# A change to a kernel

A Trainium2 kernel in Tile. Each change is traced through the code before it is run; then its result is given, and at the end why.

## The inputs

From the reference program:

~~~python
D_MODEL = 2048
BATCH = 1
SEQ = 256
DEPTH = 1
CTX_LEN = 256
GRID_W = 64
ATTN_HEADS = 8
ATTN_HEAD_DIM = 64
ATTN_VALUE_DIM = 2 * ATTN_HEAD_DIM
ATTN_WIDTH = ATTN_HEADS * ATTN_VALUE_DIM
QK_WIDTH = 2 * ATTN_HEADS * ATTN_HEAD_DIM
ROPE_THETA = 10000.0
Q_BLOCK = 128
POOL_WINDOWS = (2, 4, 8, 16)
POOL_GROUPS = len(POOL_WINDOWS)
POOL_WIDTH = D_MODEL // 2
POOL_GROUP_DIM = POOL_WIDTH // POOL_GROUPS
N_BRANCHES = 2
D_FF = 4 * D_MODEL
EPS = 1e-6
Q_OFF = 0
K_OFF = Q_OFF + QK_WIDTH
V_OFF = K_OFF + QK_WIDTH
P_OFF = V_OFF + ATTN_WIDTH
G_OFF = P_OFF + POOL_WIDTH
IN_WIDTH = G_OFF + N_BRANCHES * D_MODEL
kernel_name = "hybrid_diffattn_pool_dit_layer"
_drawn_inputs = setup_inputs
def setup_inputs(seed: int = 0) -> dict:
    key = jax.random.key(seed)
    ks = jax.random.split(key, 24)
    f32 = jnp.float32
    def nrm(k, shape, scale):
        return jax.random.normal(k, shape, f32) * scale
    return {
        "x": nrm(ks[0], (BATCH, SEQ, D_MODEL), 1.0),
        "c": nrm(ks[1], (BATCH, D_MODEL), 1.0),
        "ctx": nrm(ks[2], (BATCH, CTX_LEN, D_MODEL), 1.0),
        "c_ctx": nrm(ks[3], (D_MODEL,), 1.0),
        "w_mod": nrm(ks[4], (DEPTH, D_MODEL, 6 * D_MODEL), D_MODEL ** -0.5),
        "b_mod": nrm(ks[5], (DEPTH, 6 * D_MODEL), 0.02),
        "norm_attn_w": 1.0 + nrm(ks[6], (DEPTH, D_MODEL), 0.1),
        "w_in": nrm(ks[7], (DEPTH, D_MODEL, IN_WIDTH), D_MODEL ** -0.5),
        "q_norm_w": 1.0 + nrm(ks[8], (DEPTH, ATTN_HEAD_DIM), 0.1),
        "k_norm_w": 1.0 + nrm(ks[9], (DEPTH, ATTN_HEAD_DIM), 0.1),
        "lambda_q1": nrm(ks[10], (DEPTH, ATTN_HEAD_DIM), 0.1),
        "lambda_k1": nrm(ks[11], (DEPTH, ATTN_HEAD_DIM), 0.1),
        "lambda_q2": nrm(ks[12], (DEPTH, ATTN_HEAD_DIM), 0.1),
        "lambda_k2": nrm(ks[13], (DEPTH, ATTN_HEAD_DIM), 0.1),
        "subln_w": 1.0 + nrm(ks[14], (DEPTH, ATTN_VALUE_DIM), 0.1),
        "pool_w": nrm(ks[15], (DEPTH, POOL_GROUPS, POOL_GROUP_DIM, POOL_GROUP_DIM), POOL_GROUP_DIM ** -0.5),
        "pool_scale": 1.0 + nrm(ks[16], (DEPTH, POOL_WIDTH), 0.1),
        "w_a_up": nrm(ks[17], (DEPTH, ATTN_WIDTH, D_MODEL), ATTN_WIDTH ** -0.5),
        "w_b_up": nrm(ks[18], (DEPTH, POOL_WIDTH, D_MODEL), POOL_WIDTH ** -0.5),
        "w_o": nrm(ks[19], (DEPTH, D_MODEL, D_MODEL), D_MODEL ** -0.5),
        "norm_mlp_w": 1.0 + nrm(ks[20], (DEPTH, D_MODEL), 0.1),
        "w_ff1": nrm(ks[21], (DEPTH, D_MODEL, D_FF), D_MODEL ** -0.5),
        "w_ff2": nrm(ks[22], (DEPTH, D_FF, D_MODEL), D_FF ** -0.5),
    }
def setup_inputs(seed=0):
    import zlib
    import numpy as np
    out = dict(_drawn_inputs(seed))
    spreads = {}
    factors = {'q_norm_w': 4.508,
     'k_norm_w': 3.719,
     'lambda_q1': 200.0,
     'lambda_q2': 158.096,
     'lambda_k2': 8.0}
    for name, (base, spread) in spreads.items():
        noise = np.random.default_rng([zlib.crc32(name.encode()), seed]).standard_normal(out[name].shape)
        drawn = base * np.exp(spread * noise) if base else spread * noise
        out[name] = __import__('jax').numpy.asarray(drawn.astype(out[name].dtype))
    for name, factor in factors.items():
        out[name] = (out[name] * factor).astype(out[name].dtype)
    return out
~~~

## The kernel

This version passes the check below. Lines that stand in the diff are not repeated here, as marked.

~~~python
# ... lines 1 to 5 stand in the diff
from concourse import mybir
from concourse._compat import with_exitstack
F32 = mybir.dt.float32
F32R = mybir.dt.float32r
AF = mybir.ActivationFunctionType
ALU = mybir.AluOpType
AX = mybir.AxisListType
P = 128
D = 2048
KT = D // P
T = 256
NH = 8
EPS = 1e-6
LAM0 = 0.8 - 0.6 * math.exp(0.0)
SQ_MAX = 3.39e38
SUM_MAX = 3.385e38
WINDOWS = (2, 4, 8, 16)
PRM = {}
_o = 0
for _n, _w in (("ident", 128), ("c", 16), ("cc", 16), ("bsa", 16), ("bca", 16), ("nw", 16),
               ("pscale", 8), ("subln", 1), ("edge", 60)):
    PRM[_n] = (_o, _o + _w)
    _o += _w
PRM_W = _o
PRQ = {}
_o = 0
for _n, _w in (("cos", 128), ("sin", 128), ("wq", 64), ("wk", 64), ("lq1", 64), ("lk1", 64),
               ("lq2", 64), ("lk2", 64)):
    PRQ[_n] = (_o, _o + _w)
    _o += _w
PRQ_W = _o
@with_exitstack
def layer(ctx: ExitStack, tc, a, out):
    nc = tc.nc
    pool = ctx.enter_context(tc.tile_pool(name="sb", bufs=1))
    psum = ctx.enter_context(tc.tile_pool(name="ps", bufs=8, space=bass.MemoryType.PSUM))
    act, vec, pe, gp = nc.scalar, nc.vector, nc.tensor, nc.gpsimd
    def bank(name):
        return psum.tile([P, 512], F32, tag="ps", name=name)
    def work(name, shape=None, dt=F32):
        return pool.tile(shape or [P, 512], dt, tag="w2", name=name, bufs=7)
    def s16(name, shape, dt=F32):
        return pool.tile(shape, dt, tag="s16", name=name, bufs=7)
    def s8(name, shape, dt=F32):
        return pool.tile(shape, dt, tag="s8", name=name, bufs=2)
    def small(name, n):
        return pool.tile([P, n], F32, tag="sm", name=name, bufs=12)
    def pairtile(name):
# ... lines 54 to 74 stand in the diff
        vec.tensor_sub(lo, src, hi.bitcast(F32))
    def mm3(o, l_hi, l_lo, r_hi, r_lo, start, stop):
# ... lines 77 to 85 stand in the diff
        vec.scalar_tensor_tensor(t, y, -0.5, y, ALU.mult, ALU.mult)
        vec.tensor_mul(t, t, v)
        vec.scalar_tensor_tensor(y, t, 1.5, y, ALU.add, ALU.mult)
        return y
    prm = pool.tile([P, PRM_W], F32, tag="prm", name="prm")
    prq = s8("prq", [P, PRQ_W])
# ... lines 92 to 100 stand in the diff
        return prm[:, lo:hi]
    def pq(name):
        lo, hi = PRQ[name]
        return prq[:, lo:hi]
    ident = pr("ident")
    ones = pool.tile([P, P], F32, tag="ones", name="ones")
    vec.memset(ones, 1.0)
    ebias = pool.tile([P, 1], F32, tag="ebias", name="ebias")
# ... lines 109 to 115 stand in the diff
    vec.memset(cv.bitcast(F32), 0.0)
    silk = sil.rearrange("p a k -> p k a")
    act.copy(cv[:, :, 0:2], silk)
    vec.tensor_sub(cv[:, :, 2:4], silk, cv[:, :, 0:2].bitcast(F32))
    b1 = small("b1", 16)
    vec.tensor_scalar(b1, pr("bca"), 1.0, None, ALU.add)
    tabs = pool.tile([P, 4, 2, 64], F32, tag="tabs", name="tabs")
    wkt = pool.tile([P, 64], F32, tag="wkt", name="wkt")
    vec.tensor_copy(wkt, pq("wk"))
    for i, w in enumerate(("wq", "wk")):
        wv = pq(w)
        for t in range(2):
            vec.tensor_mul(tabs[:, 2 * i, t, :], pq("cos")[:, t * 64:t * 64 + 64], wv)
            so = tabs[:, 2 * i + 1, t, :].rearrange("p (a b f) -> p a b f", a=2, b=2)
            si = pq("sin")[:, t * 64:t * 64 + 64].rearrange("p (a b f) -> p a b f", a=2, b=2)
            wr = wv.rearrange("p (a b f) -> p a b f", a=2, b=2)
            for b in range(2):
                vec.tensor_mul(so[:, :, b, :], si[:, :, b, :], wr[:, :, 1 - b, :])
    lm = work("lm", [P, 2, 64])
    lam2 = small("lam2", 2)
    for i in range(2):
        vec.tensor_mul(lm[:, i, :], pq(f"lq{i + 1}"), pq(f"lk{i + 1}"))
    vec.reduce_sum(lam2, lm, axis=AX.X)
    act.activation(lam2, lam2, AF.Exp)
    nlam = pool.tile([P, 1], F32, tag="nlam", name="nlam")
    vec.tensor_sub(nlam, lam2[:, 1:2], lam2[:, 0:1])
# ... lines 142 to 180 stand in the diff
        ms = small("ms", 16)
        act.copy(ms, pt[:, 0:16])
        m3 = ms.rearrange("p (i c) -> p i c", c=4)
        col = small("col", 8)
        c3 = col.rearrange("p (i c) -> p i c", c=2)
        vec.tensor_add(c3, m3[:, :, 0:2], m3[:, :, 2:4])
        ks = slice(2 * j, 2 * j + 2)
        vec.tensor_add(c3[:, 0:2, :], c3[:, 0:2, :], b1[:, ks].unsqueeze(2).broadcast_to([P, 2, 2]))
# ... lines 189 to 194 stand in the diff
                                  ALU.mult, ALU.add)
            k8 = (2 * j) % 8
            ht = h[j // 4]
            split(ht[:, 0, k8:k8 + 2, :], ht[:, 1, k8:k8 + 2, :], hw)
    def tokens(nt):
        return [(hL, 0), (hL, 1), (hC, 0), (hC, 1)][:nt]
# ... lines 201 to 216 stand in the diff
        act.activation(sq, ps, AF.Square)
        ss = small("qss", 8)
        vec.reduce_sum(ss, sq.rearrange("p (h d) -> p h d", d=64), axis=AX.X)
        vec.tensor_scalar(ss, ss, 1.0 / 64, EPS, ALU.mult, ALU.add)
        r = rsq(ss, 8)
        r3 = raw.rearrange("p (h d) -> p h d", d=64)
        vec.tensor_mul(r3, r3, r.unsqueeze(2).broadcast_to([P, 8, 64]))
        m1 = work("qm1")
        m3 = m1.rearrange("p (h d) -> p h d", d=64)
        if tt < 2:
            vec.tensor_mul(m3, r3, tabs[:, tab, tt, :].unsqueeze(1).broadcast_to([P, 8, 64]))
            m2 = work("qm2")
            for ax in range(2):
                for b in range(2):
                    o = ax * 32 + b * 16
                    i = ax * 32 + (1 - b) * 16
                    vec.tensor_mul(m2.rearrange("p (h d) -> p h d", d=64)[:, :, o:o + 16], r3[:, :, i:i + 16],
                                   tabs[:, tab + 1, tt, o:o + 16].unsqueeze(1).broadcast_to([P, 8, 16]))
# ... lines 235 to 259 stand in the diff
        for name in ("ga", "cm", "sm", "gm"):
            if name == "ga":
                dst, off = ga_bc, 0
            elif name == "gm":
                mods["gm"] = s8("gm_bc", [P, D])
                dst, off = mods["gm"], 0
            else:
                if "sb" not in mods:
                    mods["sb"] = s16("sb", [P, 2, D])
                dst, off = (mods["sb"][:, 0, :], 0) if name == "cm" else (mods["sb"][:, 1, :], 0)
            for half in range(2):
                acc = pool.tile([P, 1024], F32, tag="macc", name="macc", bufs=2)
                gp.memset(acc, 0.0)
                nc.gpsimd.dma_start(acc[0:1, :], a["b_" + name][half])
                for k in range(KT):
                    raw = raw_chunk(a["w_" + name][half, k])
                    vec.scalar_tensor_tensor(acc, raw, sil[:, 0, k:k + 1], acc, ALU.mult, ALU.add)
                    yield
                for q in range(2):
                    ps = bank("late")
                    pe.matmul(ps, ones, acc[:, q * 512:q * 512 + 512], start=True, stop=True)
                    o = dst[:, half * 1024 + q * 512:half * 1024 + q * 512 + 512]
                    if name == "cm":
                        wr = work("nmw")
                        nc.gpsimd.dma_start(wr, a["nmw"][2 * half + q])
                        vec.scalar_tensor_tensor(o, ps, 1.0, wr, ALU.add, ALU.mult)
                    else:
                        act.copy(o, ps)
    late[0] = late_gen()
# ... lines 289 to 307 stand in the diff
    def scores(h, qt):
        pp, mx, sm = [], small("mx", 2), small("sm2", 2)
        bs = []
        for p in range(2):
            ps = bank("sc")
            sl = slice(64 * p, 64 * p + 64)
            pe.matmul(ps, qT[sl, h, qt * P:qt * P + P], kT[sl, h, :], start=True, stop=True)
            vec.reduce_max(mx[:, p:p + 1], ps, axis=AX.X)
            bs.append(ps)
        vec.tensor_scalar(mx, mx, -0.125, None, ALU.mult)
        for p in range(2):
            e = work("e")
            act.activation(e, bs[p], AF.Exp, bias=mx[:, p:p + 1], scale=0.125, accum_out=sm[:, p:p + 1])
            pp.append(e)
        r = small("rs", 2)
        vec.reciprocal(r, sm)
        vec.tensor_mul(r[:, 1:2], r[:, 1:2], nlam)
        vec.tensor_scalar(pp[1], pp[1], r[:, 1:2], None, ALU.mult)
        vec.scalar_tensor_tensor(pp[0], pp[0], r[:, 0:1], pp[1], ALU.mult, ALU.add)
        return pp[0]
    def a_transpose(h, qt, at):
        if qt == 0:
            aTs[h] = pool.tile([P, 4, T], F32, tag="aT", name="aT", bufs=2)
        pt = bank("aTp")
        for i in range(4):
            pe.transpose(pt[:, i * P:i * P + P], at[:, i * P:i * P + P], ident)
        act.copy(aTs[h][:, :, qt * P:qt * P + P], pt.rearrange("p (i t) -> p i t", t=P))
    def av(h):
        if h % 2 == 0:
            ob[h // 2] = bank("ob")
        ps = ob[h // 2]
        for kc in range(4):
            pe.matmul(ps[:, (h % 2) * T:(h % 2) * T + T], v[:, kc, h * P:h * P + P], aTs[h][:, kc, :],
                      start=(kc == 0), stop=(kc == 3))
        if h % 2 == 1:
            osb = work("osb")
            act.copy(osb, ps)
# ... lines 345 to 360 stand in the diff
        for u in units + [None]:
            cur = scores(*u) if u else None
            if prev is not None:
                (h, qt), at = prev
                a_transpose(h, qt, at)
# ... lines 366 to 390 stand in the diff
            s0 = 8 - w // 2
            n1 = w // 2 - 1
            e0 = PRM["edge"][0] + sum(x - 1 for x in WINDOWS[:g]) * 2
            for i in range(2):
                src, oth = work("za", [P, T + 16]), work("zb", [P, T + 16])
                gp.memset(src[:, 0:8], 0.0)
                gp.memset(src[:, T + 8:T + 16], 0.0)
                gp.tensor_copy(src[:, 8:T + 8], u[:, i, :])
                step, n = 1, T + 16
                while step < w:
                    n -= step
                    gp.tensor_add(oth[:, 0:n], src[:, 0:n], src[:, step:step + n])
                    src, oth = oth, src
                    step *= 2
                vec.tensor_mul(src[:, s0:s0 + w // 2], src[:, s0:s0 + w // 2], prm[:, e0:e0 + w // 2])
                if n1:
                    vec.tensor_mul(src[:, s0 + T - n1:s0 + T], src[:, s0 + T - n1:s0 + T],
                                   prm[:, e0 + w // 2:e0 + w // 2 + n1])
                vec.scalar_tensor_tensor(d[:, i * T:i * T + T], src[:, s0:s0 + T], 1.0 / w, u[:, i, :],
                                         ALU.mult, ALU.subtract)
# ... lines 411 to 505 stand in the diff
            vec.scalar_tensor_tensor(yt[:, t, fs], yt[:, t, fs], r2[:, t:t + 1], mods["sb"][:, 1, fs], ALU.mult, ALU.add)
            for kk in range(2):
                pe.transpose(pt[:, kk * T + t * P:kk * T + t * P + P],
                             yt[:, t, kp * T + kk * P:kp * T + kk * P + P], ident)
        k8 = (2 * kp) % 8
        ht = h2[kp // 4]
        split(ht[:, 0, k8:k8 + 2, :], ht[:, 1, k8:k8 + 2, :], pt.rearrange("p (a t) -> p a t", t=T))
    acc = s16("acc", [P, 2, D])
    acts = {}
# ... lines 515 to 521 stand in the diff
                mm3(o, hi[:, sl], lo[:, sl], act_slice(h2, k, 0), act_slice(h2, k, 1),
                    k == 0 and f % 2 == 0, k == KT - 1 and f % 2 == 1)
        at = pairtile("act")
        acts[b] = at
        for i in range(4):
            r = work("relu")
            act.activation(r, bs[i], AF.Relu)
            sq = work("rsq2")
            gp.tensor_mul(sq, r, r)
            split(at[:, 0, 2 * i:2 * i + 2, :], at[:, 1, 2 * i:2 * i + 2, :], sq.rearrange("p (a t) -> p a t", t=T))
    def ff2(b):
# ... lines 533 to 539 stand in the diff
                if b == 0:
                    act.copy(acc[:, t, gs], bs[t])
                elif b < 7:
                    vec.tensor_add(acc[:, t, gs], bs[t], acc[:, t, gs])
                else:
                    o = work("o")
                    vec.tensor_mul(o, bs[t], mods["gm"][:, gs])
                    vec.tensor_add(o, o, acc[:, t, gs])
                    nc.sync.dma_start(out[t * P:t * P + P, gs], o)
    ff1(0)
    for b in range(8):
        if b < 7:
            ff1(b + 1)
        else:
            for g in range(4):
                gs = slice(g * 512, g * 512 + 512)
                for t in range(2):
                    gp.tensor_mul(acc[:, t, gs], acc[:, t, gs], mods["gm"][:, gs])
                    gp.tensor_add(acc[:, t, gs], acc[:, t, gs], x1[:, t, gs])
        ff2(b)
def _xs(w):
    k, n = w.shape
    return w.reshape(k // 256, 2, P, n // 512, 512).transpose(3, 0, 2, 1, 4).reshape(n // 512, k // 256, P, 1024)
def _ws(w):
    k, n = w.shape
    return w.reshape(k // 1024, 8, P, n // P, P).transpose(3, 0, 2, 1, 4).reshape(n // P, k // 1024, P, 1024)
def _ko(w):
    k, n = w.shape
    return w.reshape(k // P, P, n // 1024, 1024).transpose(2, 0, 1, 3)
def _cols(v):
    return v.reshape(-1, P).T
def _layout(inp):
    f = {k: np.asarray(v) for k, v in inp.items()}
    m = {}
    def put(name, arr):
# ... lines 575 to 581 stand in the diff
        put("w_" + n, wm[:, chunk[n]].reshape(4, 4, P, 8, 256).transpose(3, 0, 2, 1, 4).reshape(8, 4, P, 1024))
    for n in ("ga", "cm", "sm", "gm"):
        put("w_" + n, _ko(wm[:, chunk[n]]))
        put("b_" + n, bm[chunk[n]].reshape(2, 1, 1024))
    put("nmw", np.broadcast_to(f["norm_mlp_w"][0].reshape(4, 1, 512), (4, P, 512)))
    wi = f["w_in"][0]
    put("w_q", _xs(wi[:, 0:1024]))
    put("w_k", _xs(wi[:, 1024:2048]))
    put("w_v", _xs(wi[:, 2048:3072]))
# ... lines 591 to 597 stand in the diff
    put("w_ff1", _ko(f["w_ff1"][0]))
    w2 = f["w_ff2"][0].reshape(8, 1024, D)
    put("w_ff2", np.stack([_xs(w2[b]) for b in range(8)]))
    edge = []
    t = np.arange(T)
    for w in WINDOWS:
        cnt = np.clip(t + w // 2, 0, T) - np.clip(t - w // 2, 0, T)
        e = np.float32(w) / cnt.astype(np.float32)
        ee = np.concatenate([e[:w // 2], e[T - (w // 2 - 1):] if w > 2 else e[:0]])
        edge.append(np.concatenate([ee, np.zeros(2 * (w - 1) - len(ee), np.float32)]))
    edge = np.concatenate(edge)
    pc = {"ident": np.eye(P, dtype=np.float32), "c": _cols(f["c"][0]), "cc": _cols(f["c_ctx"]),
          "bsa": _cols(bm[chunk["sa"]]), "bca": _cols(bm[chunk["ca"]]), "nw": _cols(f["norm_attn_w"][0]),
          "pscale": _cols(f["pool_scale"][0]), "subln": f["subln_w"][0][:, None],
          "edge": np.broadcast_to(edge, (P, len(edge)))}
    prm = np.zeros((P, PRM_W), np.float32)
    for n, v in pc.items():
        lo = PRM[n][0]
        prm[:, lo:lo + v.shape[1]] = v
    m["prm"] = prm
    inv = (np.float32(10000.0) ** (-np.arange(0, 32, 2, dtype=np.float32) / np.float32(32))).astype(np.float32)
    row = (t // 64).astype(np.float32)[:, None] * inv[None]
    col = (t % 64).astype(np.float32)[:, None] * inv[None]
    cos = np.concatenate([np.cos(row), np.cos(row), np.cos(col), np.cos(col)], 1)
    sin = np.concatenate([-np.sin(row), np.sin(row), -np.sin(col), np.sin(col)], 1)
    pc = {"cos": cos.reshape(2, P, 64).transpose(1, 0, 2).reshape(P, 128),
          "sin": sin.reshape(2, P, 64).transpose(1, 0, 2).reshape(P, 128),
          "wq": f["q_norm_w"], "wk": f["k_norm_w"], "lq1": f["lambda_q1"], "lk1": f["lambda_k1"],
          "lq2": f["lambda_q2"], "lk2": f["lambda_k2"]}
    prq = np.zeros((P, PRQ_W), np.float32)
    for n, v in pc.items():
        lo, hi = PRQ[n]
        prq[:, lo:hi] = np.broadcast_to(v, (P, hi - lo))
    m["prq"] = prq
    return m
def kernel(**inputs):
    import concourse.bacc as bacc
    from concourse.bass_utils import run_bass_kernel_spmd
    arrays = _layout(inputs)
    nc = bacc.Bacc("TRN2", target_bir_lowering=False, num_devices=1)
    aps = {n: nc.dram_tensor(f"in_{n}_dram", v.shape, mybir.dt.from_np(v.dtype), kind="ExternalInput").ap()
           for n, v in arrays.items()}
    out = nc.dram_tensor("out_0_dram", (T, D), F32, kind="ExternalOutput").ap()
    with tile.TileContext(nc) as tc:
        layer(tc, aps, out)
    r = run_bass_kernel_spmd(nc, [{f"in_{n}_dram": v for n, v in arrays.items()}], core_ids=[0])
    return r.results[0]["out_0_dram"].reshape(1, T, D)
~~~

## The check

Each version is built for the chip and then run in the instruction-level simulator with its race detector on. The run must end, and the outputs must be finite and agree with the reference within bounds. A version can fail by a data race, a semaphore race, a deadlock, NaN or inf, wrong values, a read of memory that it has not written, or a refusal by the build. The simulator fills memory that was never written with NaN and refuses most reads of bytes that still belong to an earlier tile. Tile gives a tile its slot at its first write; tiles of one tag take their slots in the order in which the code first writes them, while other ready work may be reordered; a deadlock over slots is found when the kernel is built.

## Change 1, to the kernel above

~~~diff
--- before.py
+++ after.py
@@ -1,5 +1,5 @@
 import math
-from contextlib import ExitStack
+from contextlib import ExitStack, nullcontext
 import numpy as np
 import concourse.bass as bass
 import concourse.tile as tile
@@ -54,21 +54,109 @@
         return s16(name, [P, 2, 8, T], F32R)
     late = [None]
     credit = [0.0]
-    def raw_chunk(src):
-        raw = pool.tile([P, 1024], F32, tag="raw", name="raw", bufs=5)
+    waiting = []
+    def later(n, fn):
+        waiting.append([n, fn])
+    def tick():
+        for w in waiting:
+            w[0] -= 1
+        while waiting:
+            due = [w for w in waiting if w[0] <= 0]
+            if not due:
+                break
+            waiting.remove(due[0])
+            due[0][1]()
+    def flush():
+        while waiting:
+            waiting.pop(0)[1]()
+    def raw_chunk(src, n=1024):
+        raw = pool.tile([P, n], F32, tag="raw", name="raw", bufs=5)
         nc.sync.dma_start(raw, src)
         return raw
-    def wchunk(src, rate=0.0):
-        raw = raw_chunk(src)
-        hi = pool.tile([P, 1024], F32R, tag="whi", name="whi", bufs=3)
-        lo = pool.tile([P, 1024], F32R, tag="wlo", name="wlo", bufs=3)
+    stream = []
+    def plan(name, *idx, rate=0.0):
+        stream.append(((name,) + idx, rate))
+    for m in range(9):
+        for i in range(8 if m < 8 else 0):
+            plan("w_ca" if i < 4 else "w_sa", m, i % 4)
+            if i == 0 and m > 1:
+                plan("w_q", 0, m - 2)
+            if i == 2 and m > 0:
+                plan("w_k", 0, m - 1)
+        if m == 0:
+            for i in range(4):
+                plan("cT", i)
+    for n, ch in (("w_q", 6), ("w_k", 7), ("w_q", 7)):
+        plan(n, 0, ch)
+    for n, g, rate in (("w_v", 0, 0.5), ("w_q", 1, 0.75), ("w_k", 1, 0.75), ("w_v", 1, 0.25)):
+        for ch in range(8):
+            plan(n, g, ch, rate=rate)
+    for g in range(4):
+        for i in range(4):
+            plan("w_p", 2 * g + i // 2, i % 2, rate=0.25)
+        if g > 0:
+            plan("pool_w", g - 1)
+    for fp in range(8):
+        for n in ("w_ga_in", "w_gb_in"):
+            for i in range(4):
+                plan(n, 2 * fp + i // 2, i % 2, rate=0.6)
+            if fp == 0 and n == "w_ga_in":
+                plan("pool_w", 3)
+        for n in ("w_b", "w_a"):
+            for i in range(2):
+                plan(n, 2 * fp + i, 0, rate=0.6)
+    for g in range(4):
+        for ch in range(8):
+            plan("w_o", g, ch, rate=0.6)
+            if g == 0:
+                plan("x", ch // 4, ch % 4)
+    for b in range(9):
+        for k in range(KT if b < 8 else 0):
+            plan("w_ff1", b, k, rate=0.25)
+        for g in range(4 if b > 0 else 0):
+            for ch in range(4):
+                plan("w_ff2", b - 1, g, ch, rate=0.25)
+    AHEAD = 2
+    x1s = []
+    def x1_tile():
+        if not x1s:
+            x1s.append(s16("x1", [P, 2, D]))
+        return x1s[0]
+    loaded = []
+    done = [0]
+    def load_next():
+        key, rate = stream[len(loaded)]
+        src = a[key[0]]
+        for i in key[1:]:
+            src = src[i]
+        if key[0] in ("cT", "x"):
+            dst = cT[:, 4 * key[1]:4 * key[1] + 4, :] if key[0] == "cT" else x1_tile()[:, key[1], key[2] * 512:key[2] * 512 + 512]
+            nc.sync.dma_start(dst, src)
+            loaded.append((key, None, None))
+            return
+        n = src.shape[-1]
+        raw = raw_chunk(src, n)
+        hi = pool.tile([P, n], F32R, tag="whi", name="whi", bufs=3)
+        lo = pool.tile([P, n], F32R, tag="wlo", name="wlo", bufs=3)
         act.copy(hi, raw)
         vec.tensor_sub(lo, raw, hi.bitcast(F32))
+        loaded.append((key, hi, lo))
         credit[0] += rate
         while credit[0] >= 1.0:
             credit[0] -= 1.0
             if late[0] is not None:
                 next(late[0], None)
+    def wchunk(*key):
+        while len(loaded) < min(done[0] + 1 + AHEAD, len(stream)) or loaded[done[0]][1] is None:
+            if loaded and done[0] < len(loaded) and loaded[done[0]][1] is None:
+                done[0] += 1
+                continue
+            load_next()
+        got, hi, lo = loaded[done[0]]
+        assert got == key, (got, key)
+        loaded[done[0]] = None
+        done[0] += 1
+        tick()
         return hi, lo
     def split(hi, lo, src):
         act.copy(hi, src)
@@ -77,9 +165,9 @@
         pe.matmul(o, l_hi, r_hi, start=start, stop=False)
         pe.matmul(o, l_hi, r_lo, start=False, stop=False)
         pe.matmul(o, l_lo, r_hi, start=False, stop=stop)
-    def rsq(v, n):
+    def rsq(v, n, tag=None):
         mk = (lambda nm: small(nm, n)) if n <= 16 else (lambda nm: work(nm, [P, n]))
-        y = mk("rq_y")
+        y = pool.tile([P, n], F32, tag=tag, name=tag, bufs=2) if tag else mk("rq_y")
         act.activation(y, v, AF.Ln, scale=2.0 ** -64)
         act.activation(y, y, AF.Exp, scale=-0.5, bias=ebias)
         t = mk("rq_t")
@@ -92,9 +180,8 @@
     nc.sync.dma_start(prm, a["prm"])
     xT = s16("xT", [P, KT, T])
     cT = s16("cT", [P, KT, T])
-    for dst, src in ((xT, a["xT"]), (cT, a["cT"])):
-        for i in range(4):
-            nc.sync.dma_start(dst[:, 4 * i:4 * i + 4, :], src[i])
+    for i in range(4):
+        nc.sync.dma_start(xT[:, 4 * i:4 * i + 4, :], a["xT"][i])
     nc.scalar.dma_start(prq, a["prq"])
     def pr(name):
         lo, hi = PRM[name]
@@ -109,7 +196,7 @@
     vec.memset(ebias, -32.0 * math.log(2.0))
     sg = small("sg", 32)
     act.activation(sg, prm[:, PRM["c"][0]:PRM["cc"][1]], AF.Sigmoid)
-    ls = nc.scalar.preload_act_table_set("natural_log_exp_and_others")
+    tc.keep_in_program_order(act.preload_act_table_set("natural_log_exp_and_others"))
     sil = pool.tile([P, 2, KT], F32, tag="sil", name="sil")
     vec.tensor_mul(sil.rearrange("p a k -> p (a k)"), sg, prm[:, PRM["c"][0]:PRM["cc"][1]])
     cv = s8("cv", [P, KT, P], F32R)
@@ -142,39 +229,25 @@
     vec.tensor_scalar(nlam, nlam, -LAM0, None, ALU.add)
     sub8 = pool.tile([P, 1], F32, tag="sub8", name="sub8")
     vec.tensor_scalar(sub8, pr("subln"), 1.0 - LAM0, None, ALU.mult)
-    for src in (xT, cT):
-        sb = bank("ssq")
-        for i in range(8):
-            sq = work("sq")
-            act.activation(sq, src[:, 2 * i:2 * i + 2, :].rearrange("p a t -> p (a t)"), AF.Square)
-            pe.matmul(sb, ones, sq, start=(i == 0), stop=(i == 7))
-        v = work("v", [P, T])
-        act.copy(v, sb[:, 0:T])
-        vec.tensor_add(v, v, sb[:, T:2 * T])
-        vec.tensor_scalar(v, v, 1.0 / D, EPS, ALU.mult, ALU.add)
-        r = rsq(v, T)
-        for i in range(8):
-            vec.tensor_mul(src[:, 2 * i:2 * i + 2, :], src[:, 2 * i:2 * i + 2, :],
-                           r.unsqueeze(1).broadcast_to([P, 2, T]))
     hL = [pairtile(f"hL{i}") for i in range(2)]
     hC = [pairtile(f"hC{i}") for i in range(2)]
     def act_slice(tiles, k, part):
         return tiles[k // 8][:, part, k % 8, :]
     def tok(tiles, k, part, t):
         return tiles[k // 8][:, part, k % 8, t * P:t * P + P]
-    def mod_step(j):
-        ps = bank("mod")
-        for s, w in enumerate(("w_ca", "w_sa")):
-            for ch in range(4):
-                hi, lo = wchunk(a[w][j, ch])
-                for kk in range(4):
-                    k = 4 * ch + kk
-                    sl = slice(kk * 256, kk * 256 + 256)
-                    o = ps[:, s * 256:s * 256 + 256]
-                    pe.matmul(o, cv[:, k, :], hi[:, sl], start=(k == 0), stop=False)
-                    pe.matmul(o, cv[:, k, :], lo[:, sl], start=False, stop=(k == 15))
+    def mod_chunk(m, i, ps):
+        hi, lo = wchunk("w_ca" if i < 4 else "w_sa", m, i % 4)
+        o = ps[:, i // 4 * 256:i // 4 * 256 + 256]
+        for kk in range(4):
+            k = 4 * (i % 4) + kk
+            sl = slice(kk * 256, kk * 256 + 256)
+            pe.matmul(o, cv[:, k, :], hi[:, sl], start=(k == 0), stop=False)
+            pe.matmul(o, cv[:, k, :], lo[:, sl], start=False, stop=(k == 15))
+    def mod_rows(ps):
         rows = work("rows", [4, 512])
         act.copy(rows, ps[0:4, :])
+        return rows
+    def mod_columns(j, rows, rC):
         pt = bank("modT")
         for i in range(4):
             pe.transpose(pt[:, 4 * i:4 * i + 4], rows[:, i * P:i * P + P], ident[0:4, 0:4])
@@ -189,6 +262,8 @@
         vec.tensor_mul(c3[:, 0:2, :], c3[:, 0:2, :], pr("nw")[:, ks].unsqueeze(2).broadcast_to([P, 2, 2]))
         vec.tensor_add(c3[:, 2:4, :], c3[:, 2:4, :], pr("bsa")[:, ks].unsqueeze(2).broadcast_to([P, 2, 2]))
         for t, (src, h) in enumerate(((xT, hL), (cT, hC))):
+            if t == 1:
+                normalize(cT, rC, j)
             hw = work("hw", [P, 2, T])
             for kk in range(2):
                 vec.tensor_scalar(hw[:, kk, :], src[:, 2 * j + kk, :], c3[:, kk, t:t + 1], c3[:, 2 + kk, t:t + 1],
@@ -201,16 +276,16 @@
     def xmm(banks, toks, k, hi, lo, sl, first, last):
         for ps, (h, t) in zip(banks, toks):
             mm3(ps, tok(h, k, 0, t), tok(h, k, 1, t), hi[:, sl], lo[:, sl], first, last)
-    def xstat(w, banks, toks, nk=8, rate=0.0):
+    def xstat(w, banks, toks, nk=8):
         for ch in range(nk):
-            hi, lo = wchunk(w[ch], rate)
+            hi, lo = wchunk(*w, ch)
             for kk in range(2):
                 k = 2 * ch + kk
                 xmm(banks, toks, k, hi, lo, slice(kk * 512, kk * 512 + 512), k == 0, k == 2 * nk - 1)
-            yield
+            yield len(banks)
     qT = s8("qT", [P, NH, T])
     kT = s16("kT", [P, NH, 2 * T])
-    def qk_evac(ps, tt, g, dest, tab):
+    def qk_evac(ps, tt, g, dest, tab, wait):
         raw = work("qraw")
         act.copy(raw, ps)
         sq = work("qsq")
@@ -235,25 +310,74 @@
             gp.tensor_add(m1, m1, m2)
         else:
             vec.tensor_mul(m3, r3, wkt.unsqueeze(1).broadcast_to([P, 8, 64]))
-        pt = bank("qkT")
-        for i in range(4):
-            pe.transpose(pt[:, i * P:i * P + P], m1[:, i * P:i * P + P], ident)
-        act.copy(dest[:, 4 * g:4 * g + 4, tt * P:tt * P + P], pt.rearrange("p (i t) -> p i t", t=P))
-    kb = [bank(f"k0_{t}") for t in range(4)]
-    qb = [bank(f"q0_{t}") for t in range(2)]
-    mod_step(0)
-    for j in range(8):
-        if j < 7:
-            mod_step(j + 1)
-        for w, bs in ((a["w_k"][0], kb), (a["w_q"][0], qb)):
-            hi, lo = wchunk(w[j])
-            for kk in range(2):
-                k = 2 * j + kk
-                xmm(bs, tokens(len(bs)), k, hi, lo, slice(kk * 512, kk * 512 + 512), k == 0, k == KT - 1)
+        def turn():
+            pt = bank("qkT")
+            for i in range(4):
+                pe.transpose(pt[:, i * P:i * P + P], m1[:, i * P:i * P + P], ident)
+            act.copy(dest[:, 4 * g:4 * g + 4, tt * P:tt * P + P], pt.rearrange("p (i t) -> p i t", t=P))
+        later(wait, turn)
+    def norm_rows(src):
+        sb = bank("ssq")
+        for i in range(8):
+            sq = work("sq")
+            act.activation(sq, src[:, 2 * i:2 * i + 2, :].rearrange("p a t -> p (a t)"), AF.Square)
+            pe.matmul(sb, ones, sq, start=(i == 0), stop=(i == 7))
+        v = work("v", [P, T])
+        act.copy(v, sb[:, 0:T])
+        vec.tensor_add(v, v, sb[:, T:2 * T])
+        vec.tensor_scalar(v, v, 1.0 / D, EPS, ALU.mult, ALU.add)
+        return rsq(v, T, "aT")
+    def normalize(src, r, i):
+        vec.tensor_mul(src[:, 2 * i:2 * i + 2, :], src[:, 2 * i:2 * i + 2, :], r.unsqueeze(1).broadcast_to([P, 2, T]))
+    rL = norm_rows(xT)
+    for i in range(8):
+        normalize(xT, rL, i)
+    ps = bank("mod")
+    for i in range(8):
+        mod_chunk(0, i, ps)
+    rows = mod_rows(ps)
+    while len(loaded) < 12:
+        load_next()
+    rC = norm_rows(cT)
+    def first_group(w, bs, j):
+        hi, lo = wchunk(w, 0, j)
+        for kk in range(2):
+            k = 2 * j + kk
+            for t, at in enumerate(tokens(len(bs))):
+                xmm([bs[t]], [at], k, hi, lo, slice(kk * 512, kk * 512 + 512), k == 0, k == KT - 1)
+                yield
+    def steps(g, n):
+        for _ in range(n):
+            next(g)
+    kb, qb = [], []
+    for m in range(1, 8):
+        ps = bank("mod")
+        for i in range(8):
+            mod_chunk(m, i, ps)
+            if i == 0:
+                if m == 2:
+                    qb = [bank(f"q0_{t}") for t in range(2)]
+                if m > 1:
+                    gq = first_group("w_q", qb, m - 2)
+                    steps(gq, 2)
+                mod_columns(m - 1, rows, rC)
+            elif i == 1:
+                if m > 1:
+                    steps(gq, 2)
+            else:
+                if i == 2:
+                    kb = kb or [bank(f"k0_{t}") for t in range(4)]
+                    gk = first_group("w_k", kb, m - 1)
+                steps(gk, 1 if i < 6 else 2)
+        rows = mod_rows(ps)
+    mod_columns(7, rows, rC)
+    steps(first_group("w_q", qb, 6), 4)
+    steps(first_group("w_k", kb, 7), 8)
+    steps(first_group("w_q", qb, 7), 4)
     for t in range(4):
-        qk_evac(kb[t], t, 0, kT, 2)
+        qk_evac(kb[t], t, 0, kT, 2, 2 + t)
     for t in range(2):
-        qk_evac(qb[t], t, 0, qT, 0)
+        qk_evac(qb[t], t, 0, qT, 0, 6 + t)
     ga_bc = s8("ga_bc", [P, D])
     mods = {}
     def late_gen():
@@ -289,19 +413,20 @@
     v = s16("v", [P, 4, 1024])
     def v_group(g):
         bs = [bank(f"v{g}_{t}") for t in range(4)]
-        yield from xstat(a["w_v"][g], bs, tokens(4), rate=1.0)
+        yield from xstat(("w_v", g), bs, tokens(4))
         for t in range(4):
             act.copy(v[:, t, g * 512:g * 512 + 512], bs[t])
     def k_group(g):
         bs = [bank(f"k{g}_{t}") for t in range(4)]
-        yield from xstat(a["w_k"][g], bs, tokens(4), rate=1.0)
+        yield from xstat(("w_k", g), bs, tokens(4))
         for t in range(4):
-            qk_evac(bs[t], t, g, kT, 2)
+            qk_evac(bs[t], t, g, kT, 2, 2 + t)
     def q_group(g):
         bs = [bank(f"q{g}_{t}") for t in range(2)]
-        yield from xstat(a["w_q"][g], bs, tokens(2), rate=0.5)
+        for _ in xstat(("w_q", g), bs, tokens(2)):
+            yield 0
         for t in range(2):
-            qk_evac(bs[t], t, g, qT, 0)
+            qk_evac(bs[t], t, g, qT, 0, 2 + t)
     oT = pairtile("oT")
     aTs = {}
     ob = {}
@@ -345,16 +470,18 @@
             sq = work("osq")
             act.activation(sq, ps, AF.Square)
             vec.tensor_scalar(sq, sq, SQ_MAX, None, ALU.min)
-            sp = bank("osum")
-            pe.matmul(sp, ones, sq, start=True, stop=True)
-            vv = work("ov")
-            vec.tensor_scalar(vv, sp, SUM_MAX, 1.0 / P, ALU.min, ALU.mult)
-            vec.tensor_scalar(vv, vv, EPS, None, ALU.add)
-            r = rsq(vv, 512)
-            vec.scalar_tensor_tensor(r, sp, SUM_MAX, r, ALU.is_lt, ALU.mult)
-            vec.scalar_tensor_tensor(osb, osb, sub8, r, ALU.mult, ALU.mult)
-            o2 = osb.rearrange("p (a t) -> p a t", t=T)
-            split(oT[:, 0, h - 1:h + 1, :], oT[:, 1, h - 1:h + 1, :], o2)
+            def norm():
+                sp = bank("osum")
+                pe.matmul(sp, ones, sq, start=True, stop=True)
+                vv = work("ov")
+                vec.tensor_scalar(vv, sp, SUM_MAX, 1.0 / P, ALU.min, ALU.mult)
+                vec.tensor_scalar(vv, vv, EPS, None, ALU.add)
+                r = rsq(vv, 512)
+                vec.scalar_tensor_tensor(r, sp, SUM_MAX, r, ALU.is_lt, ALU.mult)
+                vec.scalar_tensor_tensor(osb, osb, sub8, r, ALU.mult, ALU.mult)
+                o2 = osb.rearrange("p (a t) -> p a t", t=T)
+                split(oT[:, 0, h - 1:h + 1, :], oT[:, 1, h - 1:h + 1, :], o2)
+            later(4, norm)
     def attention(h0, h1):
         units = [(h, qt) for h in range(h0, h1) for qt in range(2)]
         prev = None
@@ -366,25 +493,27 @@
                 if qt == 1 and h > h0:
                     av(h - 1)
             if u is None:
+                yield
                 av(h1 - 1)
             prev = (u, cur)
             yield
     ybh = [None]
+    diff = []
     def pooling():
         yb = pairtile("yb")
         ybh[0] = yb
-        pw = [None, None]
+        diff.clear()
         for g, w in enumerate(WINDOWS):
             ps = bank("pin")
             for i in range(2):
                 for kc in range(2):
-                    hi, lo = wchunk(a["w_p"][2 * g + i, kc], 0.5)
+                    hi, lo = wchunk("w_p", 2 * g + i, kc)
                     for kk in range(8):
                         k = 8 * kc + kk
                         sl = slice(kk * P, kk * P + P)
                         mm3(ps[:, i * T:i * T + T], hi[:, sl], lo[:, sl], act_slice(hL, k, 0), act_slice(hL, k, 1),
                             k == 0, k == KT - 1)
-                    yield
+                    yield 2
             u = work("u", [P, 2, T])
             act.copy(u, ps.rearrange("p (a t) -> p a t", t=T))
             d = work("d")
@@ -411,95 +540,98 @@
             dh = work("dh", [P, 512], F32R)
             dl = work("dl", [P, 512], F32R)
             split(dh, dl, d)
-            if g % 2 == 0:
-                pw[0], pw[1] = wchunk(a["pool_w"][g // 2], 0.5)
-            pd = bank("pd")
-            for i in range(2):
-                for k in range(2):
-                    sl = slice((g % 2) * 512 + k * T + i * P, (g % 2) * 512 + k * T + i * P + P)
-                    mm3(pd[:, i * T:i * T + T], pw[0][:, sl], pw[1][:, sl], dh[:, k * T:k * T + T],
-                        dl[:, k * T:k * T + T], k == 0, k == 1)
-            y = work("py", [P, 2, T])
-            for i in range(2):
-                act.activation(y[:, i, :], pd[:, i * T:i * T + T], AF.Copy, scale=pr("pscale")[:, 2 * g + i:2 * g + i + 1])
-            split(yb[:, 0, 2 * g:2 * g + 2, :], yb[:, 1, 2 * g:2 * g + 2, :], y)
+            if g > 0:
+                pool_out(g - 1, *diff[g - 1])
+            diff.append((dh, dl))
+    def pool_out(g, dh, dl):
+        wh, wl = wchunk("pool_w", g)
+        pd = bank("pd")
+        for i in range(2):
+            for k in range(2):
+                sl = slice(k * T + i * P, k * T + i * P + P)
+                mm3(pd[:, i * T:i * T + T], wh[:, sl], wl[:, sl], dh[:, k * T:k * T + T],
+                    dl[:, k * T:k * T + T], k == 0, k == 1)
+        y = work("py", [P, 2, T])
+        for i in range(2):
+            act.activation(y[:, i, :], pd[:, i * T:i * T + T], AF.Copy, scale=pr("pscale")[:, 2 * g + i:2 * g + i + 1])
+        split(ybh[0][:, 0, 2 * g:2 * g + 2, :], ybh[0][:, 1, 2 * g:2 * g + 2, :], y)
     mix = []
-    def wstat(ps, w, f, nkc, tiles, rate):
+    def wstat(ps, w, f, nkc, tiles):
         for i in range(2):
             for kc in range(nkc):
-                hi, lo = wchunk(w[f + i, kc], rate)
+                hi, lo = wchunk(w, f + i, kc)
                 for kk in range(8):
                     k = 8 * kc + kk
                     sl = slice(kk * P, kk * P + P)
                     mm3(ps[:, i * T:i * T + T], hi[:, sl], lo[:, sl], act_slice(tiles, k, 0), act_slice(tiles, k, 1),
                         k == 0, k == 8 * nkc - 1)
-                yield
+                yield 2
     def gates():
         for fp in range(8):
             if fp % 4 == 0:
                 mix.append(pairtile(f"mix{fp // 4}"))
             part = []
-            for gname, wname in (("w_ga_in", "w_a"), ("w_gb_in", "w_b")):
+            for gname in ("w_ga_in", "w_gb_in"):
                 pg = bank("pg")
-                yield from wstat(pg, a[gname], 2 * fp, 2, hL, 0.5)
+                yield from wstat(pg, gname, 2 * fp, 2, hL)
                 sgm = work("sgm")
                 act.activation(sgm, pg, AF.Sigmoid)
+                part.append(sgm)
+                if fp == 0 and gname == "w_ga_in":
+                    pool_out(3, *diff[3])
+            for i, wname in ((1, "w_b"), (0, "w_a")):
                 py = bank("pyy")
-                yield from wstat(py, a[wname], 2 * fp, 1, [oT] if wname == "w_a" else [ybh[0]], 0.5)
-                vec.tensor_mul(sgm, sgm, py)
-                part.append(sgm)
+                yield from wstat(py, wname, 2 * fp, 1, [oT] if wname == "w_a" else [ybh[0]])
+                vec.tensor_mul(part[i], part[i], py)
             vec.tensor_add(part[0], part[0], part[1])
             k8 = (2 * fp) % 8
             m = mix[fp // 4]
             split(m[:, 0, k8:k8 + 2, :], m[:, 1, k8:k8 + 2, :], part[0].rearrange("p (a t) -> p a t", t=T))
-    def run(bulk, side=None, every=1):
-        n = 0
-        for _ in bulk:
-            n += 1
-            if side is not None and n % every == 0:
+    def run(bulk, side, every):
+        n = -every
+        for w in bulk:
+            n += w
+            while n >= every:
+                n -= every
                 next(side, None)
-        if side is not None:
-            for _ in side:
-                pass
     def chain(*gens):
         for g in gens:
             yield from g
-    run(v_group(0))
-    run(chain(k_group(1), q_group(1), v_group(1)), attention(0, 4), 3)
-    run(pooling(), attention(4, 8), 1)
-    run(gates())
-    act_ln = nc.scalar.preload_act_table_set("natural_log_exp_and_others")
-    x1 = s16("x1", [P, 2, D])
-    for t in range(2):
-        nc.gpsimd.dma_start(x1[:, t, :], a["x"][t])
+    run(v_group(0), iter(()), 1)
+    run(chain(q_group(1), k_group(1), v_group(1), pooling(), gates()), attention(0, 8), 6)
+    flush()
+    tc.keep_in_program_order(act.preload_act_table_set("natural_log_exp_and_others"))
+    x1 = x1_tile()
     ssq = small("ssq8", 8)
     yt = s16("yt", [P, 2, D])
     for g in range(4):
         bs = [bank(f"wo{t}") for t in range(2)]
         for ch in range(8):
-            hi, lo = wchunk(a["w_o"][g, ch], 0.5)
+            hi, lo = wchunk("w_o", g, ch)
             for kk in range(2):
                 k = 2 * ch + kk
                 xmm(bs, [(mix, 0), (mix, 1)], k, hi, lo, slice(kk * 512, kk * 512 + 512), k == 0, k == KT - 1)
         gs = slice(g * 512, g * 512 + 512)
+        if g == 3:
+            while "gm" not in mods:
+                next(late[0])
+        with (tc.high_priority(2000) if g == 3 else nullcontext()):
+            tmp = [work("xtmp") for t in range(2)]
+            for t in range(2):
+                vec.tensor_mul(tmp[t], bs[t], ga_bc[:, gs])
+            for t in range(2):
+                vec.tensor_add(x1[:, t, gs], tmp[t], x1[:, t, gs])
+                sq = work("x1sq")
+                act.activation(sq, x1[:, t, gs], AF.Square, accum_out=ssq[:, 4 * t + g:4 * t + g + 1])
+            if g == 3:
+                rv = small("rv", 2)
+                vec.reduce_sum(rv, ssq.rearrange("p (t g) -> p t g", g=4), axis=AX.X)
+                vec.tensor_scalar(rv, rv, 1.0 / D, EPS, ALU.mult, ALU.add)
+                r2 = rsq(rv, 2)
         for t in range(2):
-            tmp = work("xtmp")
-            vec.tensor_mul(tmp, bs[t], ga_bc[:, gs])
-            vec.tensor_add(x1[:, t, gs], tmp, x1[:, t, gs])
-            sq = work("x1sq")
-            act.activation(sq, x1[:, t, gs], AF.Square, accum_out=ssq[:, 4 * t + g:4 * t + g + 1])
-    while "gm" not in mods:
-        next(late[0])
-    for g in range(4):
-        gs = slice(g * 512, g * 512 + 512)
-        for t in range(2):
-            gp.tensor_mul(yt[:, t, gs], x1[:, t, gs], mods["sb"][:, 0, gs])
-    rv = small("rv", 2)
-    vec.reduce_sum(rv, ssq.rearrange("p (t g) -> p t g", g=4), axis=AX.X)
-    vec.tensor_scalar(rv, rv, 1.0 / D, EPS, ALU.mult, ALU.add)
-    r2 = rsq(rv, 2)
+            vec.tensor_mul(yt[:, t, gs], x1[:, t, gs], mods["sb"][:, 0, gs])
     h2 = [pairtile(f"h2_{i}") for i in range(2)]
-    for kp in range(8):
+    def hidden2(kp):
         fs = slice(kp * T, kp * T + T)
         pt = bank("h2T")
         for t in range(2):
@@ -515,7 +647,11 @@
     def ff1(b):
         bs = [bank(f"f1_{i}") for i in range(4)]
         for k in range(KT):
-            hi, lo = wchunk(a["w_ff1"][b, k], 0.5)
+            if b == 0 and k % 2 == 0:
+                for kp in ((0, 1) if k == 0 else (k // 2 + 1,)):
+                    if kp < 8:
+                        hidden2(kp)
+            hi, lo = wchunk("w_ff1", b, k)
             for f in range(8):
                 sl = slice(f * P, f * P + P)
                 o = bs[f // 2][:, (f % 2) * T:(f % 2) * T + T]
@@ -533,7 +669,7 @@
         at = [acts[b]]
         for g in range(4):
             bs = [bank(f"f2_{t}") for t in range(2)]
-            for _ in xstat(a["w_ff2"][b, g], bs, [(at, 0), (at, 1)], nk=4, rate=0.5):
+            for _ in xstat(("w_ff2", b, g), bs, [(at, 0), (at, 1)], nk=4):
                 pass
             gs = slice(g * 512, g * 512 + 512)
             for t in range(2):
@@ -575,7 +711,7 @@
         m[name] = np.ascontiguousarray(arr)
     for n, s in (("xT", "x"), ("cT", "ctx")):
         put(n, f[s][0].T.reshape(4, 4, P, T).transpose(0, 2, 1, 3))
-    put("x", f["x"][0].reshape(2, P, D))
+    put("x", f["x"][0].reshape(2, P, 4, 512).transpose(0, 2, 1, 3))
     wm, bm = f["w_mod"][0], f["b_mod"][0]
     chunk = {n: slice(i * D, (i + 1) * D) for i, n in enumerate(("sa", "ca", "ga", "sm", "cm", "gm"))}
     for n in ("ca", "sa"):
@@ -591,7 +727,7 @@
     put("w_p", _ws(wi[:, 3072:4096]))
     put("w_ga_in", _ws(wi[:, 4096:6144]))
     put("w_gb_in", _ws(wi[:, 6144:8192]))
-    put("pool_w", f["pool_w"][0].reshape(2, 2, 2, P, T).transpose(0, 3, 1, 2, 4).reshape(2, P, 1024))
+    put("pool_w", f["pool_w"][0].reshape(4, 2, P, T).transpose(0, 2, 1, 3).reshape(4, P, 512))
     put("w_a", _ws(f["w_a_up"][0]))
     put("w_b", _ws(f["w_b_up"][0]))
     put("w_o", _xs(f["w_o"][0]))
~~~

### Trace

1. Hunks in order.
   - A planned `stream`, with `load_next` and `wchunk(*key)` (tags `raw` 5, `whi`/`wlo` 3, `AHEAD = 2`), plus a `later`/`tick`/`flush` queue.
   - `rsq` gains a tag. cT loading joins the stream.
   - The table preload is held in program order.
   - mod is split into `mod_chunk`/`mod_rows`/`mod_columns`, and `first_group` is interleaved with it.
   - The `qk_evac` transpose is deferred (`turn`).
   - The end of `av` is deferred (`norm`, `later(4, norm)`), and an extra `yield` stands before `av(h1 - 1)`.
   - `pool_out` is separate, with `pool_w` in 512-wide chunks.
   - `gates` is reordered to ga, gb, b, a. `run` is weighted, with one `attention(0, 8)` beside pooling and gates.
   - x1 comes through the stream, yt is computed inside the w_o loop, `hidden2` sits inside `ff1(0)`, and the host layouts of `x` and `pool_w` change.

2. Does the consumption order match the plan? For m=1 the code takes mod chunks 0, 1, 2, then k0, then 3..7. The plan places `w_k, m-1` after i=2, which agrees. For m=2, q0 follows i=0 and k1 follows i=2. The tail is q6, k7, q7 in both. `steps(gk, ...)` makes 1+1+1+1+2+2 = 8 steps, which is 2 kk by 4 tokens; gq makes 4. In gates, ga's four chunks are followed by `pool_w` 3 and then gb, as planned. The assert holds on these.

3. Three `whi` slots: can the interleaving block? At i=3 the slots hold k, mod3 and mod4, and the load of mod5 is written before k's remaining steps. Its slot comes from mod3, whose matmuls need only `cv` and their own bank. No cycle there.

4. PSUM at m≥2: kb 4, qb 2, mod 1, modT 1 make 8 banks. `act.copy(rows, ps[0:4, :])` frees the mod bank before the next mod bank is needed. The second half's `start=True` at i=4 clears bits over the bank, as the Trainium skill's PSUM page says of `first_mm`; the first half has ended by then (k=15 at i=3), so its data stays.

5. `qk_evac` deferral: at the sixth evacuation five m1 tiles, qraw, m1 and m2 ask for 8 `w2` slots of 7. The first `turn` needs m1 of tile 0, a bank and kT, and none of these waits on m2. It can run while m2 waits, so the block resolves. The turns for the first groups fall due at ticks 2 to 7, inside the eight chunks of `v_group(0)`, before any score.

6. Now the pace of `run(chain(...), attention(0, 8), 6)`. It starts at `n = -every` = -6. Side step s therefore happens once the summed work W reaches 6 + 6s. Work: `q_group` yields 0; `k_group(1)` yields 4 eight times, so W=32; `v_group(1)` brings W to 64; pooling yields 2 sixteen times, so W=96. In gates each chunk adds 2.

7. Attention's steps: sixteen units end steps 1 to 16. The `None` pass does `a_transpose` for (7,1) and av(6), then stops at the added `yield`, ending step 17. Step 18 runs `av(h1 - 1)`, that is av(7). Middle check: step 9, the first with head 4, is at W=60, the seventh chunk of v1. The deferred k turns fall due by v1's fifth chunk, so kT is written. av(4) comes in step 13 at W=84, after v1 ended at 64. Those hold.

8. Last trip: step 17 is at W=108 and step 18 at W=114. Gates in fp=0: `w_ga_in` takes W from 96 to 104, `w_gb_in` to 112, and the first `w_b` chunk to 114. So av(7) is called at the yield of the first `w_b` chunk and queues `later(4, norm)`.

9. Does `norm` run before its oT columns are read? It is the only writer of heads 6 and 7: `split(oT[:, 0, h - 1:h + 1, :], ...)` with h=7. `tick()` is called once per `wchunk`. The counter starts at 4:
   - second `w_b` chunk: 3
   - `w_a` chunk f+0: 2
   - `w_a` chunk f+1: 1
   - first `w_ga_in` chunk of fp=1: 0, and `norm` is issued.

   Meanwhile `wstat(py, "w_a", 0, 1, [oT])` runs k=0..7 with `act_slice(tiles, k, 0)`, reading all eight heads of oT. Both `w_a` chunks of fp=0 thus come ahead of the write of heads 6 and 7 in the code.

10. Could something issue it earlier? `flush()` stands after `run`, too late. `pool_out(3, ...)` also calls `wchunk`, but after the ga chunks, before step 18. Prefetching calls `load_next` without a tick. Tile's dependencies follow traced order, so the later write becomes a write-after-read, not a producer for this read. Nothing closes the question.

11. What do those bytes hold? oT is an `s16` tile with 7 slots. Seven tiles (xT, cT, hL0, hL1, hC0, hC1, kT) come before v and oT, so oT takes a slot that an earlier tile such as xT or cT had. Heads 0 to 5 were written by the `norm` calls for h=1, 3, 5; heads 6 and 7 still hold the old tile's data. A matmul reading them is refused.

12. Remaining places, briefly.
    - `late_gen` credits reach about 80 by the end of gates; `cm` ends at the 65th call, so yt's read of `mods["sb"][:, 0, gs]` at g=0 has its writer. `sm` finishes before "gm" appears.
    - gm's remaining calls, about 31, fit the 60 or so credits before `ff1(7)` and `ff2(6)` have ended.
    - In pooling, dh/dl of the previous group, osb, u, za, zb and d crowd the 7 `w2` slots. The attention tile and osq can leave through PE work that needs no new `w2` tile, so no cycle shows.
    - `pool_w` reshaped to (4, P, 512) agrees with `k * T + i * P`.

13. Weighing: the slot pressure resolves wherever followed, and a build deadlock remains only a small possibility. The early read of oT heads 6 and 7 by `w_a` at fp=0 is fixed by trace order and holds on every schedule. The forecast is a refused read of bytes that still belong to an earlier tile.

Verdict before the run: it reads memory that it has not written, or goes out of bounds (chance of passing: 4 in 100).

### Result

The version read memory that it had not written, or went out of bounds.

~~~text
RuntimeError: Attempt to read data for sbuf tensor oT_1836 (id: 378) accessed memory that's potentially conflicting with
  - cT_65 (line 48, id: 9)
~~~

## Trying a fix

Step 9 found it, with step 11 on the slot: `oT_1836` (id 378) is read over bytes still belonging to `cT_65` (id 9, line 48). Heads 6 and 7 need their `norm` traced before the first `w_a` chunk, two ticks after av(7); only that last delay is shortened.

~~~diff
--- before.py
+++ after.py
@@ -482,5 +482,5 @@
                 o2 = osb.rearrange("p (a t) -> p a t", t=T)
                 split(oT[:, 0, h - 1:h + 1, :], oT[:, 1, h - 1:h + 1, :], o2)
-            later(4, norm)
+            later(2 if h == NH - 1 else 4, norm)
     def attention(h0, h1):
         units = [(h, qt) for h in range(h0, h1) for qt in range(2)]
~~~

av(7) runs at W=114, after the first `w_b` chunk. The second `w_b` chunk ticks once and the first `w_a` call ticks twice, so `norm` writes heads 6 and 7 before that chunk's matmuls. New risk: two sigmoid tiles, osb, osq, ov and two rsq tiles are seven `w2` tiles, exactly the slots, and osq leaves early. The other norms keep their timing. A later hidden fault remains possible. Chance of passing: 82 in 100.

The patched version passed the check.

The run confirms that the shorter delay closes the early read and still builds; the patched version was not run on a chip. The fault is cured. Given up are two of the last `norm`'s four ticks of delay. No slack is left, and no assert guards the count. One wording is false: "the first `w_a` call ticks twice". Each `wchunk` calls `tick()` once, so that call brings the second tick.

## Why change 1 failed

The rule is the check's: most reads of bytes that still belong to an earlier tile are refused, this matmul's among them. Before the change `av` did this work inline, and `run(pooling(), attention(4, 8), 1)` exhausted attention before `gates()`. A chip would be harmed too (not run): the code order makes the matmuls consume leftover bytes as heads 6 and 7.

The trace in hindsight. The forecast was right. Steps 8 and 9 decided it: step 18 at work 114 and the four-tick countdown, both of which recount correctly. Step 11 named `xT` or `cT` as the earlier owner of the slot; the message says `cT`.

The result shows that the build got past the slot-pressure doubts of steps 3, 5 and 12, since the simulator ran. The patched version keeps those lines and passed, so they are no second fault. The lines of `attention` behind step 7 are all printed, part in the kernel and part in the diff, and they fix the count of 18 steps. Step 12's "no cycle shows" was not traced in full.

To carry over. When a tile's last write is deferred by a tick counter and paced against another generator, count the work at which the final write is issued and compare it with the first read of those bytes in code order.
